# A change to a kernel

A Trainium2 kernel in Tile. Each change is traced through the code before it is run; then its result is given, and at the end why.

## The inputs

From the reference program:

~~~python
D_MODEL = 1024
BATCH = 1
SEQ = 1024
DEPTH = 2
GRID_W = 64
CTX_LEN = 256
N_EVEN = (DEPTH + 1) // 2
N_ODD = DEPTH // 2
DEEPNORM_ALPHA = (2 * DEPTH) ** 0.25
DEEPNORM_BETA = (8 * DEPTH) ** -0.25
LN_EPS = 1e-6
RMS_EPS = 1e-6
LRU_WIDTH = D_MODEL
LRU_HEADS = 16
LRU_HEAD_DIM = LRU_WIDTH // LRU_HEADS
CONV_W = 4
LRU_C = 8.0
FNET_GROUPS = 4
FNET_WIDTH = D_MODEL // 2
FNET_GROUP_DIM = FNET_WIDTH // FNET_GROUPS
MIX0_WIDTH = LRU_WIDTH + FNET_WIDTH
IN0_WIDTH = 2 * MIX0_WIDTH
MLA_HEADS = 16
Q_LORA = 256
KV_LORA = 128
QK_NOPE = 64
QK_ROPE = 32
V_DIM = 64
QK_DIM = QK_NOPE + QK_ROPE
MLA_WIDTH = MLA_HEADS * V_DIM
IN1_WIDTH = Q_LORA + KV_LORA + QK_ROPE + MLA_WIDTH
ROPE_PAIRS = QK_ROPE // 4
ROPE_THETA = 10000.0
ATTN_SCALE = QK_DIM ** -0.5
Q_BLOCK = 128
kernel_name = 'hybrid_rglru_fnet_mla_dit'
_drawn_inputs = setup_inputs
def setup_inputs(seed: int = 0) -> dict:
    key = jax.random.key(seed)
    keys = iter(jax.random.split(key, 40))
    def normal(shape, scale):
        return jax.random.normal(next(keys), shape, jnp.float32) * scale
    D = D_MODEL
    a0 = jax.random.uniform(next(keys), (N_EVEN, 2, LRU_WIDTH), jnp.float32, 0.9, 0.999)
    s = a0 ** (1.0 / LRU_C)
    lru_lambda = jnp.log(s) - jnp.log1p(-s)
    return {
        'x': normal((BATCH, SEQ, D), 1.0),
        'c': normal((BATCH, D), 1.0),
        'ctx': normal((BATCH, CTX_LEN, D), 1.0),
        'c_ctx': normal((D,), 1.0),
        'ada_w': normal((DEPTH, D, 3 * D), D ** -0.5),
        'ada_b': normal((DEPTH, 3 * D), 0.02),
        'ln_g': 1.0 + normal((DEPTH, D), 0.02),
        'ln_b': normal((DEPTH, D), 0.02),
        'w_in_rf': normal((N_EVEN, D, IN0_WIDTH), D ** -0.5),
        'conv_w': normal((N_EVEN, CONV_W, LRU_WIDTH), CONV_W ** -0.5),
        'conv_b': normal((N_EVEN, LRU_WIDTH), 0.02),
        'lru_gate_w': normal((N_EVEN, 2, 2, LRU_HEADS, LRU_HEAD_DIM, LRU_HEAD_DIM), LRU_HEAD_DIM ** -0.5),
        'lru_gate_b': normal((N_EVEN, 2, 2, LRU_WIDTH), 0.02),
        'lru_lambda': lru_lambda,
        'fnet_w': normal((N_EVEN, FNET_GROUPS, FNET_GROUP_DIM, FNET_GROUP_DIM), FNET_GROUP_DIM ** -0.5),
        'fnet_b': normal((N_EVEN, FNET_WIDTH), 0.02),
        'w_out_rf': normal((N_EVEN, MIX0_WIDTH, D), MIX0_WIDTH ** -0.5 * DEEPNORM_BETA),
        'w_in_mla': normal((N_ODD, D, IN1_WIDTH), D ** -0.5),
        'q_norm_g': 1.0 + normal((N_ODD, Q_LORA), 0.02),
        'kv_norm_g': 1.0 + normal((N_ODD, KV_LORA), 0.02),
        'w_uq': normal((N_ODD, Q_LORA, MLA_HEADS * QK_DIM), Q_LORA ** -0.5),
        'w_ukv': normal((N_ODD, KV_LORA, MLA_HEADS * (QK_NOPE + V_DIM)), KV_LORA ** -0.5),
        'w_out_mla': normal((N_ODD, MLA_WIDTH, D), MLA_WIDTH ** -0.5 * DEEPNORM_BETA),
    }
def setup_inputs(seed=0):
    import zlib
    import numpy as np
    out = dict(_drawn_inputs(seed))
    spreads = {}
    factors = {'lru_gate_b': 8.0, 'fnet_b': 8.0, 'q_norm_g': 8.0, 'kv_norm_g': 8.0}
    for name, (base, spread) in spreads.items():
        noise = np.random.default_rng([zlib.crc32(name.encode()), seed]).standard_normal(out[name].shape)
        drawn = base * np.exp(spread * noise) if base else spread * noise
        out[name] = jnp.asarray(drawn.astype(out[name].dtype))
    for name, factor in factors.items():
        out[name] = (out[name] * factor).astype(out[name].dtype)
    return out
~~~

## The kernel

This version passes the check below. Parts that the changes do not touch are left out, as marked.

~~~python
from contextlib import ExitStack
import numpy as np
import concourse.bass as bass
import concourse.tile as tile
from concourse import mybir
F32 = mybir.dt.float32
F32R = mybir.dt.float32r
AF = mybir.ActivationFunctionType
ALU = mybir.AluOpType
AX = mybir.AxisListType
PSUM = bass.MemoryType.PSUM
DRAM = bass.MemoryType.DRAM
P = 128
D = 1024
NC = 256
NL = 1024
T = NC + NL
KT = D // P
NT = T // P
H = 16
ALPHA = 4.0 ** 0.25
SCALE = 96.0 ** -0.5
LN_EPS = 1e-6
RMS_EPS = 1e-6
PB = 6
WA = 6
# ... lines 27 to 33 stand in the diff
GRP = {0: [(2, 4)], 1: [(0, 2, (0, 1, 2))], 2: [(0, 2, (3, 4, 5))], 3: [(0, 2, (6, 7)), (6, 4, (0,))], 4: [(6, 4, (1, 2, 3))], 5: [(6, 4, (4, 5, 6, 7))]}
WG = 6
WT = 3
W2 = 1
LAG = 2
UB = 3
AH = {0: (), 2: (0, 1, 2), 6: ()}
GL = {0: (0, 2, 4, 6), 2: (1, 3, 5, 7), 6: (1, 3, 5, 7)}
NW1 = 4
CH3 = ((0, 512), (512, 512), (1024, 256))
def _body(ctx, tc, ap, out, dbg=None):
    nc = tc.nc
    V, S, G, TE = nc.vector, nc.scalar, nc.gpsimd, nc.tensor
    dbg = dbg or {}
    def load(o, i):
        nc.sync.dma_start(out=o, in_=i)
    def f(x):
        return x.bitcast(F32)
    def pool(name, bufs=1, space=None, side=None):
        st = ExitStack()
# ... lines 54 to 56 left out
        p = st.enter_context(tc.tile_pool(name=name, bufs=bufs, reuse_waits="tile", **kw))
        return p, st.close
    def copy(eng, o, i):
        if eng is S:
            S.copy(out=o, in_=i)
        else:
            eng.tensor_copy(out=o, in_=i)
    def split(hi, lo, src, eh, el):
        copy(eh, hi, src)
        el.tensor_tensor(out=lo, in0=src, in1=f(hi), op=ALU.subtract)
    def mm3(o, lh, ll, rh, rl, start, stop):
        TE.matmul(o, lh, rh, start=start, stop=False)
        TE.matmul(o, lh, rl, start=False, stop=False)
        TE.matmul(o, ll, rh, start=False, stop=stop)
    const, const_c = pool("const")
    dram = ctx.enter_context(tc.tile_pool(name="dram", bufs=1, space=DRAM))
# ... lines 73 to 81 left out
    def vv(n, i=0, w=1):
        return vec[:, off[n] + i : off[n] + i + w]
    lam = vv("lam", 0, 16)
    vpos = const.tile([P, 16], F32, name="vpos")
    vneg = const.tile([P, 16], F32, name="vneg")
# ... lines 87 to 90 left out
    V.tensor_scalar(out=t0, in0=lam, scalar1=-1.0, scalar2=None, op0=ALU.mult)
    V.tensor_tensor(out=t1, in0=lam, in1=t0, op=ALU.min)
    S.activation(out=t1, in_=t1, func=AF.Exp)
    V.tensor_scalar(out=t2, in0=t1, scalar1=2.0, scalar2=None, op0=ALU.add)
    V.reciprocal(out=t2, in_=t2)
    V.tensor_tensor(out=t1, in0=t1, in1=t2, op=ALU.mult)
    V.tensor_tensor(out=t2, in0=t1, in1=t1, op=ALU.mult)
    NS = 8
    V.tensor_scalar(out=vneg, in0=t2, scalar1=2.0 / (2 * NS + 1), scalar2=2.0 / (2 * NS - 1), op0=ALU.mult, op1=ALU.add)
    for k in range(NS - 2, -1, -1):
        V.tensor_tensor(out=vneg, in0=vneg, in1=t2, op=ALU.mult)
        V.tensor_scalar(out=vneg, in0=vneg, scalar1=2.0 / (2 * k + 1), scalar2=None, op0=ALU.add)
    V.tensor_tensor(out=vneg, in0=vneg, in1=t1, op=ALU.mult)
    V.tensor_scalar(out=t0, in0=t0, scalar1=0.0, scalar2=None, op0=ALU.max)
    V.tensor_tensor(out=vpos, in0=vneg, in1=t0, op=ALU.add)
    V.tensor_scalar(out=vneg, in0=vpos, scalar1=-8.0, scalar2=None, op0=ALU.mult)
    V.tensor_scalar(out=vpos, in0=vpos, scalar1=8.0, scalar2=None, op0=ALU.mult)
# ... lines 108 to 112 left out
    def gtile(nm):
        return g_ps.tile([P, 512], F32, tag="g", name=nm)
    cond = const.tile([P, KT, 32], F32, name="cond")
    V.memset(cond, 0.0)
    cnd = const.tile([P, KT, 2], F32, name="cnd")
    load(cnd, ap["cond"])
    sgc = const.tile([P, KT, 2], F32, name="sgc")
    S.activation(out=sgc, in_=cnd, func=AF.Sigmoid)
    V.tensor_tensor(out=cond[:, :, 0:2], in0=cnd, in1=sgc, op=ALU.mult)
    mod = const.tile([P, 2, 2, 16], F32, name="mod")
    gate_dr = dram.tile([2, 2, D], F32, name="gate_dr")
    ut_p, ut_c = pool("ut", side="left")
    uh = [ut_p.tile([P, T], F32R, name=f"uh{k}") for k in range(KT)]
    ul = [ut_p.tile([P, T], F32R, name=f"ul{k}") for k in range(KT)]
    w_p, w_c = pool("w0", 2, side="left")
    ada_p, ada_c = pool("ada", side="right")
    def ada_mm(acc, w, kt, start, stop):
        for j in range(4):
            TE.matmul(acc[32 * j : 32 * j + 32, :], cond[:, kt, :], w[:, 512 * j : 512 * j + 512],
                      start=start, stop=stop, tile_position=(0, 32 * j))
# ... lines 133 to 148 stand in the diff
        for b in range(4):
            TE.transpose(tr[:, b, :], row[:, P * b : P * b + P], ident)
        bias = vv(f"adab{l}", 0, 16).rearrange("p (j b) -> p j b", b=4)
        for m in range(2):
            V.tensor_tensor(out=mod[:, l, m, :].rearrange("p (j b) -> p j b", b=4),
                            in0=tr.rearrange("p b (j r) -> p j b r", r=32)[:, :, :, m],
                            in1=bias, op=ALU.add)
        V.tensor_scalar(out=mod[:, l, :, 8:16], in0=mod[:, l, :, 8:16], scalar1=1.0, scalar2=None, op0=ALU.add)
    def ada_gate(row):
        gb = ada_p.tile([P, 512], F32, name="adagb")
        load(gb, ap["adab_g"])
        V.tensor_tensor(out=row, in0=row, in1=gb, op=ALU.add)
        for l in range(2):
            for hf in range(2):
                j = 2 * l + hf
# ... lines 164 to 169 stand in the diff
            w = a0_p.tile([P, 512], F32, tag="adaw", name=f"adaw0{h}{kt}")
            load(w, ap["ada_0"][h, kt])
            for j in range(4):
                mm = TE.matmul(acc[32 * j : 32 * j + 32, 0:P], cond[:, kt, :], w[:, P * j : P * j + P],
                               start=(kt == 0), stop=(kt == KT - 1), tile_position=(0, 32 * j))
            ada_end[h, kt] = mm.ins
        row = a0_p.tile([P, P], F32, tag="row", bufs=2, name=f"adarow0{h}")
        V.tensor_copy(out=row, in_=acc[:, 0:P])
        tr = gtile(f"adatr0{h}")
        TE.transpose(tr[:, 0:P], row, ident)
        bias = vv("adab0", 0, 16).rearrange("p (s h i) -> p s h i", s=2, i=2)
        for m in range(2):
            V.tensor_tensor(out=mod[:, 0, m, :].rearrange("p (s h i) -> p s h i", s=2, i=2)[:, :, h, :],
                            in0=tr[:, 0:P].rearrange("p (s i r) -> p s i r", s=2, r=32)[:, :, :, m],
                            in1=bias[:, :, h, :], op=ALU.add)
        V.tensor_scalar(out=mod[:, 0, :, 8 + 2 * h : 10 + 2 * h], in0=mod[:, 0, :, 8 + 2 * h : 10 + 2 * h],
                        scalar1=1.0, scalar2=None, op0=ALU.add)
    xt_p, xt_c = pool("xt", 3, side="right")
    def u0(kt):
        x = xt_p.tile([P, T], F32, tag="xt", name=f"xt{kt}")
        load(x, ap["x_cm"][:, kt, :])
        cuts = (0, NC, 512, T) if kt in CUT else (0, NC, T)
        for a, b in zip(cuts, cuts[1:]):
            m = 1 if b == NC else 0
            V.tensor_scalar(out=x[:, a:b], in0=x[:, a:b], scalar1=mod[:, 0, m, 8 + kt : 9 + kt],
                            scalar2=mod[:, 0, m, kt : kt + 1], op0=ALU.mult, op1=ALU.add)
        cuts = (0, 512, T) if kt in CUT else (0, T)
        for a, b in zip(cuts, cuts[1:]):
# ... lines 198 to 228 stand in the diff
        if c[0] == "a":
            ada_part(i)
        elif c[0] == "w":
            ws[12 - 12 * i] = w0_load(12 - 12 * i, S)
        else:
            u0(i)
    xt_c()
    a0_c()
    aw_p, aw_c = pool("adaw", 1, side="right")
    lru = None
    def silu_gate(m, p, work=()):
        z = in0(12 + m, work)
        sg = p.tile([P, T], F32, tag="sg", bufs=2 if p is lru else 1, name=f"sg{m}")
        S.activation(out=sg, in_=z[:, :T], func=AF.Sigmoid)
        V.tensor_tensor(out=sg, in0=sg, in1=z[:, :T], op=ALU.mult)
        return sg
# ... lines 245 to 340 stand in the diff
    fo_p, fo_c = pool("fo", side="left")
    ft_p, ft_c = pool("ft", side="right")
    fus = [ft_p.tile([P, T], F32, name=f"fu{i}") for i in range(2)]
    evs = ft_p.tile([P, 640], F32, name="ev")
    ods = ft_p.tile([P, 640], F32, name="od")
    fold = ft_p.tile([P, 4, 256], F32, name="fold")
    fw = ft_p.tile([P, 512], F32, name="fw")
    S.dma_start(out=fw, in_=ap["fw"])
    dft = [ft_p.tile([P, P], F32, name=n) for n in ("cosd", "sind")]
    for d, n in zip(dft, ("cosd", "sind")):
        S.dma_start(out=d, in_=ap[n])
    tabs = {}
    for n in ("cos_h", "cos_l", "sin_h", "sin_l"):
        t = ft_p.tile([P, 2, 2, 256], F32R, name=n)
        G.dma_start(out=t, in_=ap[n])
        tabs[n] = t
    tc_c = ft_p.tile([P, P], F32, name="cos_c")
    load(tc_c, ap["cos_c"])
    tc_s = ft_p.tile([P, P], F32, name="sin_c")
    load(tc_s, ap["sin_c"])
    alt = ft_p.tile([P, 256 + P], F32, name="alt")
# ... lines 362 to 368 stand in the diff
                TE.matmul(ps, d, fw, start=True, stop=True)
                S.copy(out=o, in_=ps)
        u, ev, od = fus[g % 2], evs, ods
        S.copy(out=u, in_=z[:, :T])
        cg, sgm = cw[:, P * g : P * g + P], sw[:, P * g : P * g + P]
        for s, b, n in ((0, 0, NC), (NC, NCH, NL)):
            fw_ = u[:, s + 1 : s + n // 2]
            bw_ = u[:, s + n - 1 : s + n // 2 : -1]
            V.tensor_tensor(out=ev[:, b + 1 : b + n // 2], in0=fw_, in1=bw_, op=ALU.add)
            V.tensor_tensor(out=od[:, b + 1 : b + n // 2], in0=fw_, in1=bw_, op=ALU.subtract)
        V.tensor_copy(out=ev[:, 0:1], in_=u[:, 0:1])
        V.memset(od[:, 0:1], 0.0)
        for i, (src, op) in enumerate(((ev, ALU.add), (ev, ALU.subtract), (od, ALU.subtract), (od, ALU.add))):
            V.tensor_tensor(out=fold[:, i, 1:256], in0=src[:, NCH + 1 : NCH + 256],
                            in1=src[:, NCH + 511 : NCH + 256 : -1], op=op)
        V.tensor_tensor(out=fold[:, 0, 0:1], in0=u[:, NC : NC + 1], in1=u[:, NC + NLH : NC + NLH + 1], op=ALU.add)
        V.tensor_tensor(out=fold[:, 1, 0:1], in0=u[:, NC : NC + 1], in1=u[:, NC + NLH : NC + NLH + 1], op=ALU.subtract)
        V.memset(fold[:, 2:4, 0:1], 0.0)
        mid = ft_p.tile([P, 4], F32, tag="mid", name=f"mid{g}")
        V.tensor_copy(out=mid[:, 0:1], in_=u[:, NCH : NCH + 1])
        V.tensor_copy(out=mid[:, 2:3], in_=ev[:, NCH + 256 : NCH + 257])
        for q, (s, n) in enumerate(((0, NC), (NC, NL))):
# ... lines 391 to 393 left out
            V.tensor_tensor(out=mid[:, 2 * q + 1 : 2 * q + 2], in0=pr[:, 0:1], in1=pr[:, 1:2], op=ALU.subtract)
        fo = fo_p.tile([P, T], F32, tag=f"fo{g}", name=f"fo{g}")
# ... lines 396 to 399 left out
        hl = {}
        def channel(n, f0, wt):
            def run():
                aps = gtile(f"aps{g}{n}")
                for i in range(4):
                    TE.matmul(aps[:, P * i : P * i + P], fold[:, f0 + i // 2, P * (i % 2) : P * (i % 2) + P], wt, start=True, stop=True)
                hi = ft_p.tile([P, 512], F32R, tag=f"{n}h", name=f"{n}h{g}")
                lo = ft_p.tile([P, 512], F32R, tag=f"{n}l", name=f"{n}l{g}")
                split(hi, lo, aps, S, V)
                hl[n] = (hi, lo)
            return run
        def small():
            cps = gtile(f"cps{g}")
            TE.matmul(cps[:, 0:P], ev[:, 0:NCH], cg, start=True, stop=True)
            TE.matmul(cps[:, P : 2 * P], od[:, 0:NCH], sgm, start=True, stop=True)
            TE.matmul(cps[:, 2 * P : 2 * P + 4], cg, mid, start=True, stop=True)
            TE.matmul(cps[:, 2 * P + 4 : 2 * P + 5], sgm, od[:, NCH + 256 : NCH + 257], start=True, stop=True)
            V.tensor_copy(out=cc, in_=cps[:, 0 : 2 * P])
            V.tensor_copy(out=mo, in_=cps[:, 2 * P : 2 * P + 5])
            V.tensor_scalar(out=al[:, 0:256], in0=alt[:, 0:256], scalar1=mo[:, 2:3], scalar2=vv("fnetb", g), op0=ALU.mult, op1=ALU.add)
            V.tensor_scalar(out=al[:, 256:], in0=alt[:, 256:], scalar1=mo[:, 0:1], scalar2=vv("fnetb", g), op0=ALU.mult, op1=ALU.add)
            V.tensor_scalar(out=fo[:, NCH : NCH + 1], in0=mo[:, 1:2], scalar1=(NC * P) ** -0.5, scalar2=vv("fnetb", g), op0=ALU.mult, op1=ALU.add)
            V.tensor_scalar(out=fo[:, NC + NLH : NC + NLH + 1], in0=mo[:, 3:4], scalar1=(NL * P) ** -0.5, scalar2=vv("fnetb", g), op0=ALU.mult, op1=ALU.add)
        def ctx_out():
            pc = gtile(f"pc{g}")
            TE.matmul(pc[:, 0:P], cc[:, 0:P], tc_c, start=True, stop=True)
            TE.matmul(pc[:, P : 2 * P], cc[:, P : 2 * P], tc_s, start=True, stop=True)
            V.tensor_tensor(out=al[:, 256:], in0=al[:, 256:], in1=pc[:, 0:P], op=ALU.add)
            V.tensor_tensor(out=fo[:, 0:NCH], in0=al[:, 256:], in1=pc[:, P : 2 * P], op=ALU.subtract)
            V.tensor_tensor(out=fo[:, NC - 1 : NCH : -1], in0=al[:, 257:], in1=pc[:, P + 1 : 2 * P], op=ALU.add)
        def seq(n, tn, nm):
            o = gtile(f"{nm}{g}")
            hi, lo = hl[n]
            for e in range(2):
                for i in range(2):
                    c = slice(256 * e + P * i, 256 * e + P * i + P)
                    mm3(o[:, 256 * e : 256 * e + 256], hi[:, c], lo[:, c],
# ... lines 437 to 442 left out
        def odd():
            pe, po = pes[0], seq("b", "sin", "po")
            V.tensor_tensor(out=fo[:, NC : NC + NLH : 2], in0=al[:, 0:256], in1=po[:, 0:256], op=ALU.subtract)
            V.tensor_tensor(out=fo[:, T - 2 : NC + NLH : -2], in0=al[:, 1:256], in1=po[:, 1:256], op=ALU.add)
            V.scalar_tensor_tensor(out=oo, in0=alt[:, 0:256], scalar=mo[:, 4:5], in1=po[:, 256:512], op0=ALU.mult, op1=ALU.add)
            V.scalar_tensor_tensor(out=fo[:, NC + 1 : NC + NLH : 2], in0=pe[:, 256:512], scalar=vv("fnetb", g), in1=oo,
                                   op0=ALU.add, op1=ALU.subtract)
            V.scalar_tensor_tensor(out=fo[:, T - 1 : NC + NLH : -2], in0=pe[:, 256:512], scalar=vv("fnetb", g), in1=oo,
                                   op0=ALU.add, op1=ALU.add)
            if "f" in dbg:
                load(dbg["f"][g], fo)
        nop = lambda: None
        return fo, [nop, nop, channel("a", 0, cg), channel("b", 2, sgm), small, even, odd, ctx_out]
    fos = []
    work = []
    for g in range(4):
        fo, work = fourier(g, work)
        fos.append(fo)
    sgs = []
    for g in range(4):
        sg = silu_gate(8 + g, fo_p, work)
        if g == 0:
            ft_c()
            wo_p, wo_c = pool("wo", 2, side="right")
            woh = [wo_p.tile([P, D], F32R, bufs=1, name=f"woh{k}") for k in range(WA)]
            wol = [wo_p.tile([P, D], F32R, bufs=1, name=f"wol{k}") for k in range(WA)]
            work = []
        V.tensor_tensor(out=sg, in0=sg, in1=fos[g], op=ALU.mult)
        (G if g > 1 else nc.sync).dma_start(out=y_dr[8 + g], in_=sg)
        def wo_load(k):
            r = w_p.tile([P, D], F32, tag="w", name=f"woraw{k}")
            load(r, ap["wo0"][:, k, :])
            split(woh[k], wol[k], r, S, V)
        if g:
            for k in spread(list(range(WA)), 3, g - 1):
                wo_load(k)
    ya = {}
    def y_load(t, p):
        yr = p.tile([P, 8, P], F32, tag="w" if p is w_p else "yr", name=f"yra{t}")
# ... lines 482 to 484 left out
        split(yh, yl, yr, S, G)
        ya[t] = (yh, yl)
    y_load(TOK[0], w_p)
    y_load(TOK[1], w_p)
# ... lines 489 to 498 left out
    def w1_load(k, p, tag, eh, el):
# ... lines 500 to 502 left out
        w1h[k] = q.tile([P, 416], F32R, bufs=1, name=f"w1h{k}")
        w1l[k] = q.tile([P, 416], F32R, bufs=1, name=f"w1l{k}")
        split(w1h[k], w1l[k], w, eh, el)
    for k in range(WA, 12):
        r = raw_p.tile([P, D], F32, tag="yr", name=f"woraw{k}")
        load(r, ap["wo0"][:, k, :])
        woh.append(raw_p.tile([P, D], F32R, bufs=1, name=f"woh{k}"))
        wol.append(raw_p.tile([P, D], F32R, bufs=1, name=f"wol{k}"))
        split(woh[k], wol[k], r, S, V)
    gbc = [raw_p.tile([P, D], F32, bufs=1, name=f"gbc{m}") for m in range(2)]
# ... lines 513 to 516 left out
    def layer_norm(h, o, p, nm):
        st = p.tile([P, 2, 6], F32, tag="st", name=f"st{nm}")
# ... lines 519 to 521 left out
        V.bn_aggr(out=mv, in_=st.rearrange("p a b -> p (a b)"))
        rs = p.tile([P, 1], F32, tag="rs", name=f"rs{nm}")
        S.activation(out=rs, in_=mv[:, 1:2], func=AF.Sqrt, bias=epsl)
        V.reciprocal(out=rs, in_=rs)
        V.tensor_scalar(out=o, in0=h, scalar1=mv[:, 0:1], scalar2=rs, op0=ALU.subtract, op1=ALU.mult)
    for n, t in enumerate(TOK):
# ... lines 528 to 543 left out
        ps = y_ps.tile([P, D], F32, tag="y", name=f"y{t}")
# ... lines 545 to 550 left out
        V.tensor_tensor(out=h, in0=gbc[m], in1=ps, op=ALU.mult)
        V.scalar_tensor_tensor(out=h, in0=x, scalar=ALPHA, in1=h, op0=ALU.mult, op1=ALU.add)
# ... lines 553 to 563 left out
        V.tensor_tensor(out=f1[:, m, 0, :], in0=vv("lng", 0, 8), in1=mod[:, 1, m, 8:16], op=ALU.mult)
        V.tensor_tensor(out=f1[:, m, 1, :], in0=vv("lnb", 0, 8), in1=mod[:, 1, m, 8:16], op=ALU.mult)
        V.tensor_tensor(out=f1[:, m, 1, :], in0=f1[:, m, 1, :], in1=mod[:, 1, m, 0:8], op=ALU.add)
# ... lines 567 to 589 left out
    def wg_split(m, eh, el):
        w = wraw.pop(m)
        wh = ub(f"wgh{m}").rearrange("p (k c) -> p k c", k=KT)
        wl = ub(f"wgl{m}").rearrange("p (k c) -> p k c", k=KT)
# ... lines 594 to 606 left out
    def u1_group(t0, nt, ks=range(KT)):
        m = 1 if t0 < 2 else 0
        for k in ks:
            ps = t_ps.tile([P, 512], F32, tag="tr", name=f"tr{t0}{k}")
# ... lines 611 to 615 left out
            hi, lo = (uch[k], ucl[k]) if m else (u1h[k][:, c], u1l[k][:, c])
# ... lines 617 to 624 left out
    def in1(t):
        ps = e_ps.tile([P, 512], F32, tag="in1", name=f"in1_{t}")
# ... lines 627 to 647 left out
        S.activation(out=rs[:, i0:2], in_=rs[:, i0:2], func=AF.Sqrt, bias=epsr)
        V.reciprocal(out=rs[:, i0:2], in_=rs[:, i0:2])
# ... lines 650 to 719 left out
        S.copy(out=KR1[64:96, :], in_=kr_t[64:96, :])
        V.tensor_tensor(out=KR1[96:128, :], in0=kr_t[64:96, :], in1=f(KR1)[64:96, :], op=ALU.subtract)
# ... lines 722 to 731 left out
    def prep_quad(q):
        w = pr_p.tile([P, 2, 3, P], F32, tag="wq", name=f"wq{q}")
        load(w, ap["wq"][q])
        wh = pr_p.tile([P, 2, 3, P], F32R, tag="wqh", name=f"wqh{q}")
        wl = pr_p.tile([P, 2, 3, P], F32R, tag="wql", name=f"wql{q}")
# ... lines 737 to 772 left out
    def prep_v(q):
        kh, kl = quad[q][2:4]
        def run(t):
            def r():
                quad[q][6] = vt[q % 2]
                pv = m_ps.tile([P, 512], F32, tag="m", name=f"pv{q}{t}")
                for i in range(2):
                    c = slice(P * (t + i), P * (t + i) + P)
                    mm3(pv[:, 256 * i : 256 * i + 256], kvh[:, c], kvl[:, c], kh[:, 256:512], kl[:, 256:512], True, True)
                S.copy(out=quad[q][6][:, t : t + 2, :].rearrange("p a b -> p (a b)"), in_=pv)
            return r
        return [run(t) for t in range(0, NT, 2)]
    def prep_pair(p):
        q, i = divmod(p, 2)
        wh, wl, kh, kl, roth, rotl, v = quad[q]
        b = p % 2
        def qn(hf):
            def run():
                c = slice(512 * hf, 512 * hf + 512)
                pq = m_ps.tile([P, 512], F32, tag="m", name=f"pq{p}{hf}")
                for k in range(2):
                    mm3(pq, wh[:, k, i, :], wl[:, k, i, :], qnh[k][:, c], qnl[k][:, c], k == 0, k == 1)
                split(Qh[b][:, c], Ql[b][:, c], pq, S, V)
# ... lines 796 to 802 left out
        def kn(a0, n):
            def run():
                pk = m_ps.tile([P, 512], F32, tag="m", name=f"pk{p}{a0}")
                mm3(pk[:, :n], kh[:, P * i : P * i + P], kl[:, P * i : P * i + P], kvh[:, a0 : a0 + n], kvl[:, a0 : a0 + n], True, True)
                split(Kh[b][:, a0 : a0 + n], Kl[b][:, a0 : a0 + n], pk[:, :n], S, V)
            return run
        return [qr] + [kn(a0, n) for a0, n in CH3] + [qn(0), qn(1)]
    def max_pass(p):
        nm = pr_p.tile([P, 2, 8], F32, tag="nm", bufs=2, name=f"nm{p}")
        b = p % 2
        m3s = {}
        def unit(t, i):
            def run():
                if i == 0:
                    m3s[t] = pr_p.tile([P, 2, 3], F32, tag="m3", bufs=3, name=f"m3{p}{t}")
                a0, n = CH3[i]
                ps = [m_ps.tile([P, 512], F32, tag="m", name=f"mx{p}{t}{i}{a}") for a in range(2)]
                for q, k, st in ((Qh[b], Kh[b], True), (R1[b], KR1, False)):
                    for a in range(2):
                        r = slice(64 * a, 64 * a + 64)
                        TE.matmul(ps[a][:, :n], q[r, P * t : P * t + P], k[r, a0 : a0 + n], start=st, stop=not st)
                for a in range(2):
                    V.tensor_reduce(out=m3s[t][:, a, i : i + 1], in_=ps[a][:, :n], axis=AX.X, op=ALU.max)
                if i == 2:
                    V.tensor_reduce(out=nm[:, :, t], in_=m3s[t], axis=AX.X, op=ALU.max)
# ... lines 828 to 838 left out
    order.enter_context(tc.manual_schedule(engines={e.engine for e in (TE, V, S, G)}))
    nop = lambda: None
    w3, r6 = prep_quad(0)
    work = ([lambda: [u() for u in w3]] + [nop] * WT + [lambda: trq(TOKE[-1]), rotary_keys] + [nop] * W2
            + r6 + prep_pair(0) + max_pass(0) + prep_v(0))
    step = 0
    for m in range(8):
        if m + 1 < 8:
            wg_dma(m + 1)
        wh, wl = wgs.pop(m)
        for q in range(2):
            ps = s_ps.tile([P, 2, 512], F32, tag="s", name=f"in1g{m}{q}")[:, 0, :]
# ... lines 851 to 858 left out
            sg = eg_p.tile([P, 512], F32, tag="sg1", name=f"sg1_{m}{q}")
# ... lines 860 to 870 left out
    def wo1_high(k):
        if k < 2:
            hi, lo = (lat_p.tile([P, D], F32R, tag=f"qn{x}{k}", name=f"w1o{x}{k}") for x in "hl")
        elif k == 2:
            hi, lo = (lat_p.tile([P, T], F32R, tag=f"kv{x}", name=f"w1o{x}{k}")[:, :D] for x in "hl")
        else:
            hi, lo = ((we_p if k == 3 else f1_p).tile([P, D], F32R, bufs=1, name=f"w1o{x}{k}") for x in "hl")
        w1o[k], w1p[k] = hi, lo
        S.copy(out=hi, in_=raws[k])
    def wo1_low(k):
        G.tensor_tensor(out=w1p[k], in0=raws[k], in1=f(w1o[k]), op=ALU.subtract)
        if k + 2 < 8:
            wo1_load(k + 2)
    at, at_c = pool("at", side="right")
# ... lines 885 to 887 left out
    def attend(p, hf, kt, st):
# ... lines 889 to 891 left out
        if kt == 0:
            st["sg"] = at.tile([P, 512], F32, tag="sgt", bufs=2, name=f"sgt{p}{hf}")
# ... lines 894 to 900 left out
        ps = s_ps.tile([P, 2, 512], F32, tag="s", name=f"s{p}{hf}{kt}")
# ... lines 902 to 907 left out
        S.activation(out=es, in_=ps, func=AF.Exp, scale=SCALE)
# ... lines 909 to 921 left out
    def finish(p, hf, st):
# ... lines 923 to 926 left out
            V.tensor_tensor(out=st["sg"], in0=st["sg"], in1=st["o"], op=ALU.mult)
# ... lines 928 to 936 left out
        def piece(b):
            def run():
                d = slice(P * b, P * b + P)
                V.reciprocal(out=st["ri"][:, d], in_=st["ri"][:, d])
            return run
        def last():
            V.tensor_tensor(out=st["sg"], in0=st["ri"], in1=st["sg"], op=ALU.mult)
# ... lines 944 to 957 left out
        G.tensor_tensor(out=x, in0=x, in1=ln0[:, 0, :], op=ALU.mult)
        G.tensor_tensor(out=x, in0=x, in1=ln0[:, 1, :], op=ALU.add)
# ... lines 960 to 962 left out
    for p in range(8):
        near = [[] for _ in range(2 * NT)]
        far = [[] for _ in range(2 * NT)]
        if p < 7:
# ... lines 967 to 983 left out
            elif p < 6:
                w3, r6 = prep_quad(p // 2 + 1)
                for g, u in zip((3, 4, 5, 8, 9, 10, 13, 14, 15), w3 + r6):
                    far[g].append(u)
        else:
            pr_c()
            f1_p, f1_c = pool("fin1", 2, side="left")
            g1 = f1_p.tile([P, D], F32, bufs=1, name="g1bc")
            load(g1, gate_dr[1][0:1, :].to_broadcast([P, D]))
            ln0 = f1_p.tile([P, 2, D], F32, bufs=1, name="ln0")
            load(ln0, ap["lnw0"].to_broadcast([P, 2, D]))
        if p > 5:
            for k in range(4 * (p - 6), 4 * (p - 6) + 4):
                g = 5 + 4 * k if p == 6 else 3 * k - 10
                far[g].append(lambda k=k: wo1_high(k))
                far[g + 1].append(lambda k=k: wo1_low(k))
            if p == 6:
                near[3] += [lambda k=k: wo1_load(k) for k in range(2)]
        for hf in range(2):
            st = {}
            for kt in range(NT):
# ... lines 1005 to 1011 left out
                for u in tail.get(kt, ()):
# ... lines 1013 to 1020 left out
    def out1(oh, ol, ps, pieces, group, work={}):
        for k in range(8):
            for u in work.get(k, ()):
                u()
            for a, b in ((oh, w1o), (oh, w1p), (ol, w1o)):
                for i in group:
                    TE.matmul(ps[i], a[:, k, :], b[k][:, pieces[i]],
                              start=(k == 0 and a is oh and b is w1o), stop=(k == 7 and a is ol))
    H2 = [slice(0, 512), slice(512, D)]
# ... lines 1030 to 1034 left out
    for kt in sorted(tail)[2:]:
        for u in tail[kt]:
            u()
    order.close()
    at_c()
    fp, fc = pool("fin", 2, side="right")
    ln1 = fp.tile([P, 2, D], F32, bufs=1, name="ln1")
    load(ln1, ap["lnw1"].to_broadcast([P, 2, D]))
    for t in range(8):
        oh, ol = os_.pop(t) if t in os_ else o_load(t)
        x = xs.pop(t) if t in xs else residual(t)
        h = fp.tile([P, D], F32, tag="h", name=f"hf{t}")
        cuts = (0, 512, D) if t < 7 else LC
        pieces = [slice(a, b) for a, b in zip(cuts, cuts[1:])]
        if t < 7:
            y = f_ps.tile([P, D], F32, tag="y", name=f"yf{t}") if t else y0
            ps = [y[:, c] for c in pieces]
        else:
            ps = [m_ps.tile([P, 512], F32, tag="m", name=f"yf{t}{i}")[:, : c.stop - c.start] for i, c in enumerate(pieces)]
        st = fp.tile([P, len(pieces), 6], F32, tag=f"st{len(pieces)}", name=f"stb{t}")
        for group in (range(len(pieces)),) if t < 7 else [(i,) for i in range(len(pieces))]:
            if t:
                out1(oh, ol, ps, pieces, group)
            for i in group:
                c = pieces[i]
                V.tensor_tensor(out=h[:, c], in0=g1[:, c], in1=ps[i], op=ALU.mult)
# ... lines 1061 to 1063 left out
        V.bn_aggr(out=mv, in_=st.rearrange("p a b -> p (a b)"))
        rs = fp.tile([P, 1], F32, tag="rs", name=f"rsb{t}")
        S.activation(out=rs, in_=mv[:, 1:2], func=AF.Sqrt, bias=epsl)
        V.reciprocal(out=rs, in_=rs)
        for hf in range(2):
            c = slice(512 * hf, 512 * hf + 512)
            V.scalar_tensor_tensor(out=h[:, c], in0=h[:, c], scalar=mv[:, 0:1], in1=ln1[:, 0, c], op0=ALU.subtract, op1=ALU.mult)
# ... lines 1071 to 1081 left out
VEC = (("lam", 16), ("adab0", 16), ("adab1", 16), ("convw", 32), ("convb", 8), ("gateb", 32), ("fnetb", 4),
       ("lng", 8), ("lnb", 8), ("qng", 2), ("kvng", 1))
def _round12(x):
    b = np.ascontiguousarray(x, np.float32).view(np.uint32).astype(np.uint64)
    b = (b + 0x7FF + ((b >> 12) & 1)) & 0xFFFFF000
    return b.astype(np.uint32).view(np.float32)
def _constants():
    c = {"ident": np.eye(P, dtype=np.float32)}
    d = np.arange(P)
    ph = 2 * np.pi * ((d[:, None] * d[None, :]) % P) / P
    c["cosd"], c["sind"] = np.cos(ph).astype(np.float32), np.sin(ph).astype(np.float32)
    def seq(n):
        i = np.arange(n // 2)
        ph = 2 * np.pi * ((i[:, None] * i[None, :]) % n) / n
        s = (n * P) ** -0.5
        return np.cos(ph) * s, np.sin(ph) * s
    for n, t in zip(("cos", "sin"), seq(NL)):
        t = t[:256].reshape(2, P, 256, 2).transpose(1, 3, 0, 2)
        hi = _round12(t)
        for e, x in (("h", hi), ("l", _round12(t - hi))):
            c[f"{n}_{e}"] = np.ascontiguousarray(x)
    for n, t in zip(("cos", "sin"), seq(NC)):
        c[f"{n}_c"] = t.astype(np.float32)
    alt = np.concatenate([(-1.0) ** np.arange(256) * (NL * P) ** -0.5, (-1.0) ** np.arange(P) * (NC * P) ** -0.5])
    c["alt"] = np.tile(alt.astype(np.float32), (P, 1))
    inv = (np.float32(10000.0) ** (-np.arange(8, dtype=np.float32) / np.float32(8))).astype(np.float32)
    n = np.arange(NL)
    ang = np.stack([(n // 64).astype(np.float32)[:, None] * inv, (n % 64).astype(np.float32)[:, None] * inv], 1)
    cs, sn = np.cos(ang).astype(np.float32), np.sin(ang).astype(np.float32)
    rc = np.stack([cs, cs], 2).reshape(NL, 32)
    rs = np.stack([-sn, sn], 2).reshape(NL, 32)
    c["ropec_tm"] = np.ascontiguousarray(rc.reshape(8, P, 32).transpose(1, 0, 2))
    c["ropes_tm"] = np.ascontiguousarray(rs.reshape(8, P, 32).transpose(1, 0, 2))
    c["ropec_cm"] = np.ascontiguousarray(np.tile(rc.T, (4, 1)))
    c["ropes_cm"] = np.ascontiguousarray(np.tile(rs.T, (4, 1)))
    return c
def _layout(x, c, ctx, c_ctx, ada_w, ada_b, ln_g, ln_b, w_in_rf, conv_w, conv_b, lru_gate_w, lru_gate_b,
            lru_lambda, fnet_w, fnet_b, w_out_rf, w_in_mla, q_norm_g, kv_norm_g, w_uq, w_ukv, w_out_mla):
    a = dict(_constants())
    def cm(v):
        return np.asarray(v).reshape(-1, P).T
    tok = np.concatenate([ctx[0], x[0]], 0)
    a["x_cm"] = tok.T.reshape(KT, P, T).transpose(1, 0, 2)
    a["x_tm"] = tok.reshape(NT, P, D)
    a["cond"] = np.stack([cm(c[0]), cm(c_ctx)], -1)
    a["ada_1"] = ada_w[1, :, :2048].reshape(KT, P, 2048)
    a0 = ada_w[0, :, :2048].reshape(KT, P, 2, 4, 256)
    a["ada_0"] = a0.transpose(3, 0, 1, 2, 4).reshape(4, KT, P, 512)
    a["ada_g"] = np.concatenate([ada_w[l, :, 2048:].reshape(KT, P, 1024) for l in range(2)], 2)
    gb = np.zeros((P, 512), np.float32)
    for j in range(4):
        gb[32 * j : 32 * j + 2] = ada_b[j // 2, 2048 + 512 * (j % 2) : 2560 + 512 * (j % 2)]
    a["adab_g"] = gb
    vec = {
        "lam": np.concatenate([cm(lru_lambda[0, d]) for d in range(2)], 1),
# ... lines 1137 to 1154 stand in the diff
    a["lnw1"] = np.stack([ln_g[1], ln_b[1]])[None]
    w1 = w_in_mla[0]
    a["w1s"] = w1[:, :416].reshape(KT, P, 416).transpose(1, 0, 2)
    a["w1g"] = w1[:, 416:].reshape(KT, P, 8, P).transpose(2, 1, 0, 3)
    wq = w_uq[0].reshape(2, P, 4, 4, 96)
    nope = wq[..., :64].reshape(2, P, 4, 2, P)
    rope = wq[..., 64:].reshape(2, P, 4, 1, P)
    a["wq"] = np.concatenate([nope, rope], 3).transpose(2, 1, 0, 3, 4)
    wk = w_ukv[0].reshape(P, 4, 4, 128)
    a["wkv"] = np.concatenate([wk[..., :64].reshape(P, 4, 256), wk[..., 64:].reshape(P, 4, 256)], 2).transpose(1, 0, 2)
    a["wo1"] = w_out_mla[0].reshape(8, P, D).transpose(1, 0, 2)
    return {k: np.ascontiguousarray(v) for k, v in a.items()}
def kernel(**inputs):
    import concourse.bacc as _bacc
    from concourse.bass_utils import run_bass_kernel_spmd as _run
    arrays = _layout(**{k: np.asarray(v) for k, v in inputs.items()})
# ... lines 1171 to 1176 left out
    with tile.TileContext(nc) as tc, ExitStack() as ctx:
# ... lines 1178 to 1180 left out
~~~

## The check

Each version is built for the chip and then run in the instruction-level simulator with its race detector on. The run must end, and the outputs must be finite and agree with the reference within bounds. A version can fail by a data race, a semaphore race, a deadlock, NaN or inf, wrong values, a read of memory that it has not written, or a refusal by the build. The simulator fills memory that was never written with NaN and refuses most reads of bytes that still belong to an earlier tile. Tile gives a tile its slot at its first write; tiles of one tag take their slots in the order in which the code first writes them, while other ready work may be reordered; a deadlock over slots is found when the kernel is built. The race detector takes semaphore waits and drains, with what follows from them, as order. Queue order serves between TensorE's matmuls and transposes, except in the row-tile case below; on another engine it does not order a compute instruction's write after an earlier compute instruction's read, whatever the distance. It also counts as data races, when nothing orders them, two engines on one PSUM bank and 32-partition quadrant, reads included; two matmuls from different row tiles of one tiling mode into one bank and quadrant; and two Pool instructions in which different Q7 cores both read or both write the same 16 partitions, the cores being counted from each operand's start partition. A wait on an engine's compute instruction covers its earlier compute instructions. Most reads of SBUF or PSUM bytes last written under another tensor's name are refused, padding included.

## Change 1, to the kernel above

~~~diff
--- before.py
+++ after.py
@@ -27,7 +27,6 @@
 LC = (0, 512, 768, D)
 IA = {(12, 4): (3, 7), (0, 4): (3, 7)}
 CUT = (0, 1)
-PD = {0: 8, 1: 8}
 ORD = "a0 w0 u0 u1 a1 w1 u2 u3 a2 u4 u5 a3 u6 u7"
 TOK = (2, 3, 4, 5, 6, 7, 8, 9, 0, 1)
 TOKE = (2, 3, 4, 5, 0, 1, 6, 7, 8, 9)
@@ -133,16 +132,18 @@
     def ada_units(src, row, nm):
         us = []
         for kt in range(KT):
+            def dma(kt=kt):
+                adaw[nm, kt] = aw_p.tile([P, 2048], F32, tag="adaw", name=f"adaw{nm}{kt}")
+                load(adaw[nm, kt], src[kt])
             def u(kt=kt):
-                w = aw_p.tile([P, 2048], F32, tag="adaw", name=f"adaw{nm}{kt}")
-                load(w, src[kt])
+                w = adaw.pop((nm, kt))
                 acc = gtile(f"ada{nm}{kt}")
                 ada_mm(acc, w, kt, True, True)
                 if kt == 0:
                     V.tensor_copy(out=row, in_=acc)
                 else:
                     V.tensor_tensor(out=row, in0=row, in1=acc, op=ALU.add)
-            us.append(u)
+            us.append((dma, u))
         return us
     def ada_mod(l, row):
         tr = gtile(f"adatr{l}").rearrange("p (b c) -> p b c", b=4)
@@ -164,6 +165,7 @@
                 load(gate_dr[l][:, 512 * hf : 512 * hf + 512], row[32 * j : 32 * j + 2, :])
     a0_p, a0_c = pool("adaw0", 8, side="right")
     ada_end = {}
+    adaw = {}
     def ada_part(h):
         acc = gtile(f"ada0{h}")
         for kt in range(KT):
@@ -198,31 +200,43 @@
             split(uh[kt][:, a:b], ul[kt][:, a:b], x[:, a:b], S, V)
     row1 = ada_p.tile([P, 512], F32, name="adarow1")
     rowg = ada_p.tile([P, 512], F32, name="adarowg")
-    ada_work = ada_units(ap["ada_1"], row1, "m") + [lambda: ada_mod(1, row1)]
-    ada_work += ada_units(ap["ada_g"], rowg, "g") + [lambda: ada_gate(rowg)]
+    ada_work = ada_units(ap["ada_1"], row1, "m") + [(None, lambda: ada_mod(1, row1))]
+    ada_work += ada_units(ap["ada_g"], rowg, "g") + [(None, lambda: ada_gate(rowg))]
     y_dr = dram.tile([12, P, T], F32, name="y_dr")
     def spread(work, n, i):
         return work[len(work) * i // n : len(work) * (i + 1) // n]
-    def in0(m, work=()):
+    def in0(m, work=(), at=None):
         wh, wl = ws.pop(m) if m in ws else w0_load(m)
         z = z_ps.tile([P, 1536], F32, tag="z", name=f"z{m}")
         for kt in range(KT):
             with tc.issue_after(ada_end[IA[m, kt]]) if (m, kt) in IA else ExitStack():
-                for wi, ui in ((wh, uh), (wh, ul), (wl, uh)):
+                for i, (wi, ui) in enumerate(((wh, uh), (wh, ul), (wl, uh))):
                     for a, n in CH3:
                         TE.matmul(z[:, a : a + n], wi[:, kt, :], ui[kt][:, a : a + n],
                                   start=(kt == 0 and ui is uh and wi is wh),
                                   stop=(kt == KT - 1 and wi is wl))
+                    for u in at.get(3 * kt + i, ()) if at else ():
+                        u()
             for u in spread(work, KT, kt):
                 u()
         return z
-    def w0_load(m, eh=V):
-        w = w_p.tile([P, KT, P], F32, tag="w", name=f"w0_{m}")
-        load(w, ap["w0"][m])
+    wr = {}
+    def w0_dma(m):
+        wr[m] = w_p.tile([P, KT, P], F32, tag="w", name=f"w0_{m}")
+        load(wr[m], ap["w0"][m])
+    def w0_high(m, eh=V):
         wh = w_p.tile([P, KT, P], F32R, tag="wh", name=f"w0h_{m}")
         wl = w_p.tile([P, KT, P], F32R, tag="wl", name=f"w0l_{m}")
-        split(wh, wl, w, eh, G)
-        return wh, wl
+        copy(eh, wh, wr[m])
+        ws[m] = wh, wl
+    def w0_low(m):
+        wh, wl = ws[m]
+        G.tensor_tensor(out=wl, in0=wr.pop(m), in1=f(wh), op=ALU.subtract)
+    def w0_load(m, eh=V):
+        w0_dma(m)
+        w0_high(m, eh)
+        w0_low(m)
+        return ws[m]
     ws = {}
     for c in ORD.split():
         i = int(c[1])
@@ -245,96 +259,171 @@
     def put(m, y):
         load(y_dr[m], y)
     lru, lru_c = pool("lru", side="right")
-    def conv(j, work=()):
-        z = in0(j, work)
-        xc = lru.tile([P, T], F32, tag="xc", bufs=2, name=f"xc{j}")
-        S.activation(out=xc, in_=z[:, :T], func=AF.Identity, scale=vv("convw", 4 * j + 1), bias=vv("convb", j))
-        for k in (0, 2, 3):
-            for s, e in ((0, NC), (NC, T)):
-                lo, hi = max(s, s + 1 - k), min(e, e + 1 - k)
-                V.scalar_tensor_tensor(out=xc[:, lo:hi], in0=z[:, lo + k - 1 : hi + k - 1],
-                                       scalar=vv("convw", 4 * j + k), in1=xc[:, lo:hi], op0=ALU.mult, op1=ALU.add)
-        gw = lru.tile([P, 4, P], F32, tag="gw", name=f"gw{j}")
-        load(gw, ap["gw"][j])
-        gh = lru.tile([P, 4, P], F32R, tag="gh", name=f"gh{j}")
-        gl = lru.tile([P, 4, P], F32R, tag="gl", name=f"gl{j}")
-        split(gh, gl, gw, V, G)
-        xh = lru.tile([P, T], F32R, tag="xh", name=f"xh{j}")
-        xl = lru.tile([P, T], F32R, tag="xl", name=f"xl{j}")
-        split(xh, xl, xc, V, V)
-        return xc, gh, gl, xh, xl
+    CUTS = [(k, max(lo, lo + 1 - k), min(e, e + 1 - k)) for k in (0, 2, 3) for lo, e in ((0, NC), (NC, T))]
+    zc, xcs, gws, gt, th, aa, hls, sgs_ = {}, {}, {}, {}, {}, {}, {}, {}
+    def conv_bias(j):
+        xcs[j] = lru.tile([P, T], F32, tag="xc", bufs=2, name=f"xc{j}")
+        S.activation(out=xcs[j], in_=zc[j][:, :T], func=AF.Identity, scale=vv("convw", 4 * j + 1), bias=vv("convb", j))
+    def conv_taps(j, cuts):
+        xc = xcs[j]
+        for k, lo, hi in cuts:
+            V.scalar_tensor_tensor(out=xc[:, lo:hi], in0=zc[j][:, lo + k - 1 : hi + k - 1],
+                                   scalar=vv("convw", 4 * j + k), in1=xc[:, lo:hi], op0=ALU.mult, op1=ALU.add)
+    def gw_dma(j):
+        gws[j] = lru.tile([P, 2, P], F32, tag="gw", name=f"gw{j}")
+        load(gws[j], ap["gw"][j])
+    def gw_split(j):
+        gh = lru.tile([P, 2, P], F32R, tag="gh", name=f"gh{j}")
+        gl = lru.tile([P, 2, P], F32R, tag="gl", name=f"gl{j}")
+        split(gh, gl, gws[j], V, G)
+        gws[j] = gh, gl
+    def x_split(j, part):
+        if part == 0:
+            hls[j] = [lru.tile([P, T], F32R, tag=f"x{c}", name=f"x{c}{j}") for c in "hl"]
+            V.tensor_copy(out=hls[j][0], in_=xcs[j])
+        else:
+            V.tensor_tensor(out=hls[j][1], in0=xcs[j], in1=f(hls[j][0]), op=ALU.subtract)
     def lt(nm):
         return lru.tile([P, T], F32, tag="lt", bufs=9, name=nm)
-    def gate_units(j, c):
-        xc, gh, gl, xh, xl = c
-        gt = {}
-        us = []
+    def gates(j, d, c):
+        def run():
+            a, n = CH3[c]
+            if c == 0:
+                for g in range(2):
+                    gt[j, d, g] = lt(f"gate{d}{g}_{j}")
+            gh, gl = gws[j]
+            xh, xl = hls[j]
+            ps = [gtile(f"gps{j}{d}{c}{h}") for h in range(2)]
+            for i, (w, x) in enumerate(((gh, xh), (gh, xl), (gl, xh))):
+                for h in range(2):
+                    r = slice(64 * h, 64 * h + 64)
+                    TE.matmul(ps[h][:, :n], w[r, d, :], x[r, a : a + n], start=(i == 0), stop=(i == 2))
+            for h in range(2):
+                for g in range(2):
+                    r = slice(64 * g, 64 * g + 64)
+                    S.activation(out=gt[j, d, g][64 * h : 64 * h + 64, a : a + n], in_=ps[h][r, :n], func=AF.Sigmoid,
+                                 bias=vv("gateb", 4 * j + 2 * h + d)[r, :])
+        return run
+    def chain(j):
+        c = {}
+        def tanh(d):
+            th[j, d] = lt(f"th{d}_{j}")
+            S.activation(out=th[j, d], in_=gt[j, d, 0], func=AF.Tanh, scale=vpos[:, 8 * d + j : 8 * d + j + 1])
+        def exp(d):
+            aa[j, d] = lt(f"aa{d}_{j}")
+            S.activation(out=aa[j, d], in_=gt[j, d, 0], func=AF.Exp, scale=vneg[:, 8 * d + j : 8 * d + j + 1])
+        def square(d):
+            S.activation(out=gt[j, d, 0], in_=aa[j, d], func=AF.Square)
+        def beta(d):
+            V.scalar_tensor_tensor(out=th[j, d], in0=gt[j, d, 0], scalar=1.0, in1=th[j, d], op0=ALU.add, op1=ALU.mult)
+        def root(d):
+            S.activation(out=th[j, d], in_=th[j, d], func=AF.Sqrt)
+        def drive(d):
+            G.tensor_tensor(out=gt[j, d, 1], in0=gt[j, d, 1], in1=xcs[j], op=ALU.mult)
+        def scaled(d):
+            V.tensor_tensor(out=gt[j, d, 1], in0=gt[j, d, 1], in1=th[j, d], op=ALU.mult)
+        def scan(d):
+            r, i, a = th[j, d], gt[j, d, 1], aa[j, d]
+            if d == 0:
+                c1, c2, e = slice(0, NC), slice(NC, T), slice(NC - 1, NC)
+            else:
+                c1, c2, e = slice(NC - 1, None, -1), slice(T - 1, NC - 1, -1), slice(0, 1)
+            V.tensor_tensor_scan(out=r[:, c1], data0=a[:, c1], data1=i[:, c1], initial=0.0, op0=ALU.mult, op1=ALU.add)
+            V.tensor_tensor_scan(out=r[:, c2], data0=a[:, c2], data1=i[:, c2], initial=r[:, e], op0=ALU.mult, op1=ALU.add)
+        def both():
+            G.tensor_tensor(out=th[j, 0], in0=th[j, 0], in1=th[j, 1], op=ALU.add)
+            if "hs" in dbg:
+                load(dbg["hs"][j], th[j, 0])
+        def gated():
+            sg = sgs_.pop(j)
+            V.tensor_tensor(out=sg, in0=sg, in1=th[j, 0], op=ALU.mult)
+            put(j, sg)
+        for n, u in (("tanh", tanh), ("exp", exp), ("square", square), ("beta", beta), ("root", root),
+                     ("drive", drive), ("scaled", scaled), ("scan", scan)):
+            for d in range(2):
+                c[n, d] = lambda u=u, d=d: u(d)
+        c["both"], c["gated"] = both, gated
+        return c
+    def silu(j, part):
+        if part == 0:
+            sgs_[j] = lru.tile([P, T], F32, tag="sg", bufs=2, name=f"sg{j}")
+            S.activation(out=sgs_[j], in_=zc[12 + j][:, :T], func=AF.Sigmoid)
+        else:
+            V.tensor_tensor(out=sgs_[j], in0=sgs_[j], in1=zc[12 + j][:, :T], op=ALU.mult)
+    zc[12] = in0(12)
+    silu(0, 0)
+    silu(0, 1)
+    zc[0] = in0(0)
+    conv_bias(0)
+    conv_taps(0, CUTS)
+    gw_dma(0)
+    gw_split(0)
+    x_split(0, 0)
+    x_split(0, 1)
+    w0_load(1)
+    ada_work[0][0]()
+    order0 = ExitStack()
+    order0.enter_context(tc.manual_schedule(engines={e.engine for e in (TE, V, S, G)}))
+    def ada_next():
+        _, u = ada_work.pop(0)
+        u()
+        if ada_work and ada_work[0][0]:
+            ada_work[0][0]()
+    ch = {}
+    def slots0(j):
+        w = {p: [] for p in range(48)}
+        def put_(p, *us):
+            w[p] += us
+        ch[j] = chain(j)
+        c, b = ch[j], ch.get(j - 1)
+        A, B = j + 1, 13 + j
+        if j < 7:
+            put_(0, lambda: w0_dma(B), lambda: gw_dma(A))
+            put_(4, lambda: w0_high(B), lambda: w0_low(B))
+        if b:
+            put_(0, b["square", 1])
+            put_(1, b["beta", 0])
+            put_(2, b["root", 0])
+            put_(3, b["beta", 1])
+            put_(4, b["root", 1])
+            put_(5, b["scaled", 0], b["scan", 0])
+            put_(6, b["scaled", 1], b["scan", 1])
+            put_(7, lambda: silu(j, 0))
+            put_(11, lambda: silu(j, 1))
+            put_(12, b["both"])
+            put_(21, b["gated"])
+        us = [gates(j, d, k) for d in range(2) for k in range(3)]
+        for p, u in zip(UNITS[0 if j == 0 else 1 if j < 7 else 2], us):
+            put_(p, u)
+        if j == 7:
+            return w
+        put_(21, c["drive", 0])
+        put_(24, lambda: conv_bias(A))
+        put_(25, lambda: conv_taps(A, CUTS[:2]))
+        put_(28, lambda: conv_taps(A, CUTS[2:]))
+        put_(24, lambda: w0_dma(j + 2) if j < 6 else w0_dma(8))
+        put_(30, lambda: w0_high(j + 2 if j < 6 else 8), lambda: w0_low(j + 2 if j < 6 else 8))
+        put_(35, c["drive", 1], lambda: x_split(A, 0), lambda: x_split(A, 1), lambda: gw_split(A))
+        for p in (37, 41, 45):
+            put_(p, lambda: ada_next() if ada_work else None)
+        put_(36, c["tanh", 0], c["tanh", 1])
+        put_(39, c["exp", 0])
+        put_(42, c["exp", 1])
+        put_(46, c["square", 0])
+        return w
+    UNITS = ((16, 21, 24, 27, 31, 34), (10, 15, 20, 23, 29, 34), (8, 12, 15, 17, 20, 23))
+    for j in range(7):
+        w = slots0(j)
+        zc[j + 1] = in0(j + 1, at={p: w[p] for p in range(24)})
+        zc[13 + j] = in0(13 + j, at={p: w[24 + p] for p in range(24)})
+    z8 = in0(8, at=slots0(7))
+    order0.close()
+    c = ch[7]
+    for n in ("drive", "tanh", "exp", "square", "beta", "root", "scaled", "scan"):
         for d in range(2):
-            for g in range(2):
-                for a, n in CH3:
-                    def u(d=d, g=g, a=a, n=n):
-                        if a == 0:
-                            gt[d, g] = lt(f"gate{d}{g}_{j}")
-                        ps = gtile(f"gps{j}{d}{g}{a}")
-                        i = 2 * d + g
-                        mm3(ps[:, :n], gh[:, i, :], gl[:, i, :], xh[:, a : a + n], xl[:, a : a + n], True, True)
-                        S.activation(out=gt[d, g][:, a : a + n], in_=ps[:, :n], func=AF.Sigmoid, bias=vv("gateb", 4 * j + i))
-                    us.append(u)
-        return us, gt
-    def lru_chain(j, xc, gt):
-        hs = []
-        th, aa = [], []
-        for d in range(2):
-            th.append(lt(f"th{d}_{j}"))
-            S.activation(out=th[d], in_=gt[d, 0], func=AF.Tanh, scale=vpos[:, 8 * d + j : 8 * d + j + 1])
-        for d in range(2):
-            aa.append(lt(f"aa{d}_{j}"))
-            S.activation(out=aa[d], in_=gt[d, 0], func=AF.Exp, scale=vneg[:, 8 * d + j : 8 * d + j + 1])
-        for d in range(2):
-            G.tensor_tensor(out=gt[d, 1], in0=gt[d, 1], in1=xc, op=ALU.mult)
-        for d in range(2):
-            S.activation(out=gt[d, 0], in_=aa[d], func=AF.Square)
-            V.scalar_tensor_tensor(out=th[d], in0=gt[d, 0], scalar=1.0, in1=th[d], op0=ALU.add, op1=ALU.mult)
-        for d in range(2):
-            S.activation(out=th[d], in_=th[d], func=AF.Sqrt)
-        for d in range(2):
-            r, i, a, t = gt[d, 0], gt[d, 1], aa[d], th[d]
-            V.tensor_tensor(out=i, in0=i, in1=t, op=ALU.mult)
-            if d == 0:
-                V.tensor_tensor_scan(out=r[:, 0:NC], data0=a[:, 0:NC], data1=i[:, 0:NC],
-                                     initial=0.0, op0=ALU.mult, op1=ALU.add)
-                V.tensor_tensor_scan(out=r[:, NC:T], data0=a[:, NC:T], data1=i[:, NC:T],
-                                     initial=r[:, NC - 1 : NC], op0=ALU.mult, op1=ALU.add)
-            else:
-                c = slice(NC - 1, None, -1)
-                l = slice(T - 1, NC - 1, -1)
-                V.tensor_tensor_scan(out=r[:, c], data0=a[:, c], data1=i[:, c],
-                                     initial=0.0, op0=ALU.mult, op1=ALU.add)
-                V.tensor_tensor_scan(out=r[:, l], data0=a[:, l], data1=i[:, l],
-                                     initial=r[:, 0:1], op0=ALU.mult, op1=ALU.add)
-            hs.append(r)
-        G.tensor_tensor(out=hs[0], in0=hs[0], in1=hs[1], op=ALU.add)
-        if "hs" in dbg:
-            load(dbg["hs"][j], hs[0])
-        return hs[0]
-    aw1 = spread(ada_work, 8, 0)
-    sg0 = silu_gate(0, lru)
-    cv = conv(0, aw1[:1])
-    nop = lambda: None
-    for j in range(8):
-        us, gt = gate_units(j, cv)
-        a1 = spread(ada_work, 8, j) if j else aw1[1:]
-        if j < 7:
-            pad = [nop] * PD.get(j, 0)
-            nxt = conv(j + 1, pad + us[:8] + a1[:1] + us[8:])
-            h = lru_chain(j, cv[0], gt)
-            sg = silu_gate(j, lru, a1[1:]) if j else sg0
-        else:
-            sg = silu_gate(j, lru, us + a1)
-            h = lru_chain(j, cv[0], gt)
-        V.tensor_tensor(out=sg, in0=sg, in1=h, op=ALU.mult)
-        put(j, sg)
-        cv = nxt
+            c[n, d]()
+    c["both"]()
+    c["gated"]()
     lru_c()
     aw_c()
     ada_c()
@@ -362,7 +451,7 @@
     load(alt, ap["alt"])
     NLH, NCH = NL // 2, NC // 2
     def fourier(g, work=()):
-        z = in0(8 + g, work)
+        z = in0(8 + g, work) if g else z8
         if g == 0:
             for d, o, n in zip(dft, (cw, sw), "cs"):
                 ps = gtile(f"dft_{n}")
@@ -1137,18 +1226,13 @@
         "adab0": cm(ada_b[0, :2048]), "adab1": cm(ada_b[1, :2048]),
         "convw": conv_w[0].reshape(4, 8, P).transpose(2, 1, 0).reshape(P, 32),
         "convb": cm(conv_b[0]),
-        "gateb": lru_gate_b[0].reshape(4, 8, P).transpose(2, 1, 0).reshape(P, 32),
+        "gateb": lru_gate_b[0].reshape(2, 2, 8, 2, 64).transpose(1, 4, 2, 3, 0).reshape(P, 32),
         "fnetb": cm(fnet_b[0]), "lng": cm(ln_g[0]), "lnb": cm(ln_b[0]),
         "qng": cm(q_norm_g[0]), "kvng": cm(kv_norm_g[0]),
     }
     a["vec"] = np.concatenate([vec[n] for n, _ in VEC], 1)
     a["w0"] = w_in_rf[0].reshape(KT, P, 24, P).transpose(2, 1, 0, 3)
-    gw = np.zeros((8, P, 4, P), np.float32)
-    for j in range(8):
-        for h in range(2):
-            s = slice(64 * h, 64 * h + 64)
-            gw[j, s, :, s] = lru_gate_w[0].reshape(4, H, 64, 64)[:, 2 * j + h].transpose(1, 0, 2)
-    a["gw"] = gw
+    a["gw"] = lru_gate_w[0].reshape(2, 2, 8, 2, 64, 64).transpose(2, 3, 4, 0, 1, 5).reshape(8, P, 2, P)
     a["fw"] = fnet_w[0].transpose(1, 0, 2).reshape(P, 512)
     a["wo0"] = w_out_rf[0].reshape(12, P, D).transpose(1, 0, 2)
     a["lnw0"] = np.stack([ln_g[0], ln_b[0]])[None]
~~~

### Trace

1. Hunks in order.
- `PD` is removed.
- `ada_units` splits into `dma`/`u` pairs over tag "adaw" (1 buffer) with dict `adaw`.
- `in0` gains `at`, a map from 0..23 to callbacks run after each group of three matmuls.
- `w0_load` splits into `w0_dma`, `w0_high`, `w0_low` (tags "w", "wh", "wl", 2 buffers each).
- The LRU section is rewritten as `slots0(j)`, 48 positions per j, under `manual_schedule` on TE, V, S, G. It touches tags "xc" (2), "gw", "gh", "gl", "xh", "xl" (1 each), "lt" (9), "sg" (2), the g banks and the z banks.
- `fourier(0)` takes `z8`.
- `gateb` and `gw` change layout; gw becomes [P,2,P].

2. Host layouts. Is the gate order kept? `gw` axes (d,g,j,h,in,out) become (j,h,in,d,g,out), so the row is 64h+in and the column of block d is 64g+out. `w[r, d, :]` with r = 64h.. yields output partitions 64g+out, and `ps[h][r, :n]` takes them by g into gt partitions 64h... `gateb` becomes row 64g+i, column 4j+2h+d, read as `4 * j + 2 * h + d` on rows 64g... The old index was 2d+g, which agrees.

3. Gate matmuls. Two row tiles (0 and 64) run together. Can they meet in one bank? `ps = [gtile(...) for h in range(2)]` gives each row tile its own PSUM tile, and two live tiles do not share a bank. The g pool must hold two: `pe, po = pes[0], seq("b", "sin", "po")` already keeps two live. A slot's next user waits for ScalarE's read, which itself waited for the matmuls. ScalarE reads PSUM, which the Trainium skill's PSUM page allows for any dtype.

4. Weight slots. Entering j=0, "wh" has seen 12, 0, 1. At position 4, `w0_high(13)` takes the slot of 0, whose matmuls are already issued. At 30, `w0_high(2)` takes the slot of 1, whose matmuls ended at 23. For j=3, 16 is split at 4 and 5 at 30, each into a slot whose matmuls are finished. At j=6 position 24, `w0_dma(8)` is chosen, and `in0(8)` pops it. The order is consistent.

5. z slots. The pool's line is left out. Under two slots of three banks, z13 follows z0 (convolved before `order0`); z2 follows z1, read at 24, 25 and 28; z14 follows z13, read at 7 and 11. No release stands after its taker in that case.

6. Single-buffer tags. At 35, `x_split(A, 0)` and `gw_split(A)` replace xh, xl, gh and gl of j. The last gate unit of j stands at 34 in `UNITS[0]` and `UNITS[1]`, so the reads precede. `gw_dma(1)` at 0 follows `gw_split(0)`.

7. "lt" slots: eight tiles per j. gt[j-1,0,0] ends at 1, gt[j-1,1,0] at 3, the driven gates and aa at 5 and 6, th1 at 12, th0 at 21. The next pair is first written at 10 and the next at 23, so at most 4 of the 9 slots are held at 10, and at most 8 later. No cycle.

8. ada work: 18 entries, three pops for each of seven j, guarded by `if ada_work else None`. The dma of the next entry is issued after the pop; `(None, ...)` entries skip it, and the entry after them is requested when they are popped. `adaw.pop` always finds its key.

9. Gate results against their readers, for j ≥ 1. `us` runs d=0 chunks 0,1,2, then d=1. With `UNITS[1]` = (10, 15, 20, 23, 29, 34), chunk 2 of d=0 is at 20. `put_(21, c["drive", 0])` reads `gt[j, d, 1]` over all 1280 columns at 21, after all three. d=1 ends at 34 and `c["drive", 1]` is at 35. Both are complete.

10. The same for j=0. `UNITS[0]` = (16, 21, 24, 27, 31, 34), so d=0 chunk 0 is at 16, chunk 1 at 21, chunk 2 at 24. `put_(21, c["drive", 0])` is not conditional on j (only `if j == 7` returns before it). At 21 the list holds the chunk 1 gates, put first, then the drive. Chunk 2, `CH3[2]` = (1024, 256), is emitted three positions later. Does anything write `gt[0, 0, 1][:, 1024:1280]` earlier? The tile is made in `gates` at c == 0, and its only other writers are the sigmoids of the three chunks (chunks 0 and 1 cover 0..1023), the drive itself and later `scaled`. So the GpSimd multiply `G.tensor_tensor(out=gt[j, d, 1], in0=gt[j, d, 1], in1=xcs[j], op=ALU.mult)` reads 256 columns in all partitions that nothing has written under this tile.

11. Could scheduling mend it? Dependencies follow emission: the chunk 2 sigmoids are emitted after the drive, so they become writers waiting for that read, not producers. `manual_schedule` also lists G and S. The order is fixed, so no race arises; it is simply wrong.

12. What the bytes hold. These are the first "lt" tiles, so nothing of the LRU filled the slot; it is NaN-filled memory or bytes of a closed right-side pool such as xt or a0, and either read is faulty. If it were let through, chunk 2 would overwrite the product with a bare sigmoid, so `scaled` would miss the factor xc in columns 1024..1279 and the values would be wrong too.

13. Remaining places. The tail for j=7 runs after position 23, where `UNITS[2]` ends, so its drives see full gates. `fourier(0)` uses `z8`, kept in its z slot. gw, gh and gl shrink from 2 KiB to 1 KiB, so space is not under pressure from them.

14. Weighing. The read in step 10 is certain on every schedule and comes in the first LRU block. A wrong value would only follow it, and NaN on the way is the nearest other label. The forecast is a read of unwritten (or another tile's) bytes by the first `drive`.

Verdict before the run: it reads memory that it has not written, or goes out of bounds (chance of passing: 4 in 100).

### Result

The version read memory that it had not written, or went out of bounds.

~~~text
RuntimeError: Attempt to read data for sbuf tensor gate01_0_687 (id: 103) accessed memory that's potentially conflicting with
  - adaw034_398 (line 172, 
~~~

## Trying a fix

Step 10 found it: `gate01_0` is `gt[0, 0, 1]`, and `adaw034`, made at line 172 in the `a0_p` pool, left the bytes; the message is cut after that line. Only the j=0 drive must follow chunk 2 at 24, since for later j chunk 2 is at 20.

~~~diff
--- before.py
+++ after.py
@@ -398,5 +398,5 @@
         if j == 7:
             return w
-        put_(21, c["drive", 0])
+        put_(24 if j == 0 else 21, c["drive", 0])
         put_(24, lambda: conv_bias(A))
         put_(25, lambda: conv_taps(A, CUTS[:2]))
~~~

At 24 the gate unit is put first, so all 1280 columns of `gt[0, 0, 1]` are written before the drive. Its next reader, `scaled`, comes in the following block, and no tile or slot is added. Drive 1, the later blocks and the tail already follow their gates. What remains is a fault in the rest of the new schedule that this early stop hid, such as ScalarE writes across partition halves. Chance of passing: 85 in 100.

The patched version passed the check.

The run confirms that the drive, emitted after the third gate unit, ends the refused read, and that no other fault shows in this check; the patched version was not run on a chip. The patch cures the fault. By the code, setting the third entry of `UNITS[0]` to 21 would also put chunk 2 before the drive; 22 or 23 would not. That was not run. "for later j chunk 2 is at 20" fails for j=7: `UNITS[2]` puts it at 15. This does no harm, as `slots0(7)` returns before the drive is placed.

## Why change 1 failed

The deciding rule is in the section on the check: most reads of bytes that still belong to an earlier tile are refused. Before the change, `lru_chain` was called only after all gate units of that j had been emitted, so its multiply depended on every sigmoid that wrote its tile.

On a chip the values would be wrong (not run). The drive would multiply leftovers by `xc`; the later sigmoid would then overwrite those columns with bare gate values, so `scaled` and the scan would miss the factor `xc` there.

The trace in hindsight. Step 10 decided it. Step 9 holds as well for j = 1 to 6 (20 before 21, 34 before 35). Its heading says j ≥ 1, but j = 7 uses `UNITS[2]` and has its drives in the tail, which step 13 covers. The positions 10 and 23 in step 7 are likewise those of `UNITS[1]`. Step 12 left open whether the bytes were NaN fill or a closed pool's; the result settles that they belong to an `adaw0` tile of the a0 pool. The recount of step 7 (4 held at 10, at most 8 later) and of step 8 (18 entries, 21 pops) stands. Steps 3 and 5 rested partly on left-out lines, the g and z pool sizes; step 5 said so and stayed conditional. The patched version passed with both pools as they are.

To carry over. When hand-placed positions differ by iteration, as `UNITS[0]` does from `UNITS[1]`, compare each fixed-position consumer with the position of the last producer of the bytes it reads, in every table it is used with, the first iteration included.
